# A change to a kernel

A Trainium2 kernel in Tile. Each change is traced through the code before it is run; then its result is given, and at the end why.

## The inputs

From the reference program:

~~~python
D_MODEL = 1024
BATCH = 1
SEQ = 256
DEPTH = 2
N_A = DEPTH // 2
N_B = DEPTH - N_A
CONV_W = 3
N_HEADS = 16
HEAD_DIM = D_MODEL // N_HEADS
ATT_DIM = N_HEADS * HEAD_DIM
MOBA_BLOCK = 256
MOBA_TOP_K = 3
Q_CHUNK = 128
N_BUCKETS = 32
MAX_EXACT = N_BUCKETS // 2
REL_MAX_DIST = 128
D_FF = 2816
FFN_CONV_W = 3
EPS = 1e-6
NEG = -1e30
kernel_name = "yoco_shortconv_moba_convglu"
_drawn_inputs = setup_inputs
def setup_inputs(seed: int = 0) -> dict:
    key = jax.random.key(seed)
    ks = jax.random.split(key, 20)
    f32 = jnp.float32
    nrm = lambda k, shape, sc: (jax.random.normal(k, shape, f32) * sc)
    gain = lambda k, shape: 1.0 + 0.05 * jax.random.normal(k, shape, f32)
    return {
        "x": jax.random.normal(ks[0], (BATCH, SEQ, D_MODEL), f32),
        "a_norm": gain(ks[1], (N_A, D_MODEL)),
        "a_w_in": nrm(ks[2], (N_A, D_MODEL, 3 * D_MODEL), D_MODEL ** -0.5),
        "a_conv": nrm(ks[3], (N_A, CONV_W, D_MODEL), CONV_W ** -0.5),
        "a_w_out": nrm(ks[4], (N_A, D_MODEL, D_MODEL), D_MODEL ** -0.5),
        "kv_norm": gain(ks[5], (D_MODEL,)),
        "w_k": nrm(ks[6], (D_MODEL, ATT_DIM), D_MODEL ** -0.5),
        "w_v": nrm(ks[7], (D_MODEL, ATT_DIM), D_MODEL ** -0.5),
        "b_norm": gain(ks[8], (N_B, D_MODEL)),
        "b_w_q": nrm(ks[9], (N_B, D_MODEL, ATT_DIM), D_MODEL ** -0.5),
        "b_w_o": nrm(ks[10], (N_B, ATT_DIM, D_MODEL), ATT_DIM ** -0.5),
        "rel_bias": nrm(ks[11], (N_BUCKETS, N_HEADS), 0.5),
        "f_norm": gain(ks[12], (DEPTH, D_MODEL)),
        "f_w_up": nrm(ks[13], (DEPTH, D_MODEL, 2 * D_FF), D_MODEL ** -0.5),
        "f_conv": nrm(ks[14], (DEPTH, FFN_CONV_W, 2 * D_FF), FFN_CONV_W ** -0.5),
        "f_conv_b": nrm(ks[15], (DEPTH, 2 * D_FF), 0.02),
        "f_w_down": nrm(ks[16], (DEPTH, D_FF, D_MODEL), D_FF ** -0.5),
        "final_norm": gain(ks[17], (D_MODEL,)),
    }
def setup_inputs(seed=0):
    import zlib
    import numpy as np
    out = dict(_drawn_inputs(seed))
    spreads = {}
    factors = {'kv_norm': 5.23, 'b_norm': 8.0, 'f_conv_b': 3.465}
    for name, (base, spread) in spreads.items():
        noise = np.random.default_rng([zlib.crc32(name.encode()), seed]).standard_normal(out[name].shape)
        drawn = base * np.exp(spread * noise) if base else spread * noise
        out[name] = __import__('jax').numpy.asarray(drawn.astype(out[name].dtype))
    for name, factor in factors.items():
        out[name] = (out[name] * factor).astype(out[name].dtype)
    return out
~~~

## The kernel

This version passes the check below.

~~~python
import math
from contextlib import ExitStack
import numpy as np
import concourse.bass as bass
import concourse.tile as tile
from concourse import mybir
from concourse._compat import with_exitstack
from concourse.masks import make_identity
F32 = mybir.dt.float32
F32R = mybir.dt.float32r
I32 = mybir.dt.int32
AF = mybir.ActivationFunctionType
OP = mybir.AluOpType
S = 256
D = 1024
KT = D // 128
NH = 16
FF = 2816
FJ = FF // 128
EPS = 1e-6
NEG = -1e30
N_BUCKETS = 32
MAX_EXACT = 16
REL_MAX_DIST = 128
BIG = 2 * KT * 128
SMALL = KT * 128
P_AN, P_KVN, P_BN, P_FN, P_FIN, P_CONV, P_FCW, P_FCB = 0, 8, 16, 24, 40, 48, 72, 336
P_ALL = 424
OUT_SHAPE = (S, D)
def f32(ap):
    return ap.bitcast(F32)
@with_exitstack
def yoco_kernel(ctx: ExitStack, tc: tile.TileContext, t: dict, out: bass.AP):
    nc = tc.nc
    V, A, G, PE = nc.vector, nc.scalar, nc.gpsimd, nc.tensor
    const = ctx.enter_context(tc.tile_pool(name="const", bufs=1))
    wpool = ctx.enter_context(tc.tile_pool(name="wpool", bufs=1))
    act = ctx.enter_context(tc.tile_pool(name="act", bufs=2))
    tmp = ctx.enter_context(tc.tile_pool(name="tmp", bufs=2))
    dram = ctx.enter_context(tc.tile_pool(name="dram", bufs=1, space=bass.MemoryType.DRAM))
    psum = ctx.enter_context(tc.tile_pool(name="psum", bufs=1, space=bass.MemoryType.PSUM))
    ctx.enter_context(tc.manual_schedule())
    HALVES = (slice(0, 256), slice(256, 512))
    RAW_BUFS = {"B": 3, "S": 3}
    by_tag = {"B": [], "S": []}
    ptr = {"B": [0, 0], "S": [0, 0]}
    class Unit:
        def __init__(self, src, n, slots=(0, 1, 2)):
            self.src, self.n, self.tag = src, n, "B" if n == BIG else "S"
            self.raw = self.hi = self.lo = None
            self.used = False
            mine = by_tag[self.tag]
            self.at = len(mine)
            last = {s: max([u.at for u in mine if u.slot == s], default=-1) for s in slots}
            self.slot = min(slots, key=lambda s: (last[s], s))
            self.prev = mine[last[self.slot]] if last[self.slot] >= 0 else None
            mine.append(self)
        def load(self, part=0, parts=1):
            if self.raw is None:
                self.raw = wpool.tile([128, self.n], F32, name="raw" + self.tag, bufs=RAW_BUFS[self.tag])
            c = slice(part * self.n // parts, (part + 1) * self.n // parts)
            nc.sync.dma_start(self.raw[:, c], self.src[:, c])
        def split_hi(self, part=0, parts=1):
            if self.hi is None:
                self.hi = wpool.tile([128, self.n], F32R, name=f"hi{self.tag}{self.slot}")
            c = slice(part * self.n // parts, (part + 1) * self.n // parts)
            A.activation(self.hi[:, c], self.raw[:, c], AF.Copy)
        def split_lo(self, part=0, parts=1):
            if self.lo is None:
                self.lo = wpool.tile([128, self.n], F32R, name=f"lo{self.tag}{self.slot}")
            c = slice(part * self.n // parts, (part + 1) * self.n // parts)
            V.tensor_sub(self.lo[:, c], self.raw[:, c], f32(self.hi[:, c]))
        def v(self, part, m):
            return part.rearrange("p (a m c) -> p a m c", m=m, c=self.n // (m * KT))
    def hi(tag, part=0, parts=1):
        n = ptr[tag][0]
        if n < len(by_tag[tag]) and (by_tag[tag][n].prev is None or by_tag[tag][n].prev.used):
            by_tag[tag][n].split_hi(part, parts)
            ptr[tag][0] += part == parts - 1
    def lo(tag, part=0, parts=1):
        n = ptr[tag][1]
        if n < len(by_tag[tag]) and by_tag[tag][n].hi is not None:
            by_tag[tag][n].split_lo(part, parts)
            if part == parts - 1:
                ptr[tag][1] += 1
                if n + RAW_BUFS[tag] < len(by_tag[tag]):
                    by_tag[tag][n + RAW_BUFS[tag]].load()
    MC = [Unit(t["w_mc"][j], BIG) for j in range(KT)]
    MB, MO = [], []
    for j in range(KT):
        MB.append(Unit(t["w_mb"][j], SMALL))
        if j >= 3:
            MO += [Unit(t["w_mo"][i], SMALL) for i in ((0, 1) if j == 3 else (j - 2,))]
    MO += [Unit(t["w_mo"][j], SMALL) for j in (KT - 2, KT - 1)]
    UP, DN = [None, None], [None, None]
    UP[0] = [Unit(t["w_up"][0, i], BIG) for i in range(FJ)]
    DN[0] = [Unit(t["w_dn"][0, i], SMALL) for i in range(FJ)]
    heads = [("v", 0), ("v", 1), ("v", 2)] + [("q", j) for j in range(KT)] + [("v", 3)]
    WH = {k: Unit(t["w_v" if k[0] == "v" else "w_qk"][k[1]], BIG, (0, 1)) for k in heads}
    WO = [Unit(t["w_o"][j], SMALL) for j in range(KT)]
    UP[1] = [Unit(t["w_up"][1, i], BIG, (0, 1) if i < 2 else (0, 1, 2)) for i in range(FJ)]
    DN[1] = [Unit(t["w_dn"][1, i], SMALL) for i in range(FJ)]
    ones = const.tile([128, 128], F32, name="ones")
    G.memset(ones, 1.0)
    each = const.tile([128, 192], F32R, name="each")[:, 48:176]
    warm = psum.tile([128, 512], F32, name="misc", bufs=1)
    for _ in range(10):
        PE.matmul(warm[:, :128], ones, ones, start=True, stop=True)
    first = const.tile([128, 1], F32, name="first")
    A.activation(first, ones[:, 0:1], AF.Copy)
    A.activation(each, ones, AF.Copy, scale=1.0 / D)
    xT = act.tile([128, KT, S], F32, name="xres", bufs=1)
    pk = const.tile([128, P_ALL], F32, name="pk")
    nc.scalar.dma_start(pk[:, :P_FCW], t["pk"][:, :P_FCW])
    for q in range(4):
        nc.sync.dma_start(xT[:, 2 * q:2 * q + 2, :], t["xT"][:, 2 * q:2 * q + 2, :])
        MC[0].load(q, 4)
        MB[0].load(q, 4)
    for q in range(4):
        MC[1].load(q, 4)
    MB[1].load()
    MC[2].load()
    for u in by_tag["S"][2:RAW_BUFS["S"]]:
        u.load()
    nc.sync.dma_start(pk[:, P_FCW:], t["pk"][:, P_FCW:])
    rb = tmp.tile([33, NH + 16], F32, name="rb", bufs=1)[:, :NH]
    ident = const.tile([128, 128], F32, name="ident")
    make_identity(nc, ident)
    def par(c, k=0):
        return pk[:, c + k:c + k + 1]
    def mm3(o, wh, wl, xh, xl, start, stop):
        PE.matmul(o, wh, xh, start=start, stop=False, skip_group_check=True)
        PE.matmul(o, wh, xl, start=False, stop=False, skip_group_check=True)
        PE.matmul(o, wl, xh, start=False, stop=stop, skip_group_check=True)
    def up_step(u, o, xh, xl, m, ks=range(KT), first=0, again=False):
        assert u.lo is not None
        wh, wl = u.v(u.hi, m), u.v(u.lo, m)
        for k in ks:
            h, lw = (xh.again, xl.again) if again and k == 0 else (xh[:, k, :], xl[:, k, :])
            for i in range(m):
                mm3(o[:, i, :], wh[:, k, i, :], wl[:, k, i, :], h, lw,
                    start=(k == first and i == 0), stop=(k == KT - 1))
        u.used = ks[-1] == KT - 1
    def down_bank(u, b, acc, hh, hl, first, last):
        for m in (2 * b, 2 * b + 1):
            mm3(acc[b][:, m % 2, :], u.hi[:, m * 128:(m + 1) * 128], u.lo[:, m * 128:(m + 1) * 128],
                hh, hl, start=(first and m % 2 == 0), stop=last)
    def token_bank(u, b, acc, hh, hl, first, last, c=slice(0, 512)):
        tok, f = slice(b // 2 * 128, b // 2 * 128 + 128), slice(b % 2 * 512 + c.start, b % 2 * 512 + c.stop)
        o = acc[b].rearrange("p a s -> p (a s)")[:, c]
        PE.matmul(o, hh[:, tok], u.hi[:, f], start=first, stop=False, skip_group_check=True)
        PE.matmul(o, hh[:, tok], u.lo[:, f], start=False, stop=False, skip_group_check=True)
        PE.matmul(o, hl[:, tok], u.hi[:, f], start=False, stop=last, skip_group_check=True)
    def down_step(u, acc, h, first=False, bank=down_bank):
        assert u.lo is not None
        for b in range(4):
            bank(u, b, acc, *h, first, False)
        u.used = True
    def down_last(u2, acc, h2, bank=down_bank):
        for b in range(4):
            for n in range(2):
                assert u2[n].lo is not None
                bank(u2[n], b, acc, *h2[n], False, n == 1)
        for u in u2:
            u.used = True
    def token_last(us, acc, hs):
        for u in us:
            assert u.lo is not None
        for n, u in enumerate(us):
            for b in (0, 1):
                token_bank(u, b, acc, *hs[n], False, n == len(us) - 1)
        for b in (2, 3):
            for n, u in enumerate(us):
                final = n == len(us) - 1
                if b == 3 and final:
                    for c in HALVES:
                        token_bank(u, b, acc, *hs[n], False, True, c)
                else:
                    token_bank(u, b, acc, *hs[n], False, final)
        for u in us:
            u.used = True
    def acc_bank():
        return psum.tile([128, 2, S], F32, name="acc", bufs=4)
    def up_bank():
        return psum.tile([128, 2, S], F32, name="up", bufs=3)
    def rev(a):
        return a[..., ::-1]
    def same(a):
        return a
    def shifted(pool, name, tag, rows, **kw):
        t = pool.tile([128, rows * S + 64], F32R, name=name, tag=tag, **kw)
        return t[:, 48:48 + rows * S].rearrange("p (k s) -> p k s", s=S)
    class Rows:
        def __init__(self, name, moved):
            t = act.tile([128, (KT + 1) * S + 64], F32R, name=name, tag=name)
            self.again = t[:, 32:32 + S]
            self.rows = t[:, 48 + S:48 + S + KT * S].rearrange("p (k s) -> p k s", s=S)
            self.moved = moved
        def __getitem__(self, i):
            return self.again[:, i[2]] if self.moved and i[1] == 0 else self.rows[i]
    def parts_tiles(moved=False):
        return Rows("xh", moved), Rows("xl", moved)
    def tile_0_again(xh, xl):
        A.activation(xh.again, f32(xh[:, 0, :]), AF.Copy)
        V.tensor_copy(xl.again, f32(xl[:, 0, :]))
    def split_act(src, n):
        h, lw = (tmp.tile([128, 384 + 64], F32R, name="s" + x, tag="z" + x, bufs=4)[:, 16:16 + n]
                 for x in "hl")
        return (h, lw), lambda: A.activation(h, src, AF.Copy), lambda: V.tensor_sub(lw, src, f32(h))
    def scaled_hi(x, gain, ks, xh, order=same):
        for k in ks:
            A.activation(xh[:, k, :], order(x[:, k, :]), AF.Identity, scale=par(gain, k))
    def scaled_lo(x, gain, ks, xh, xl, order=same):
        for k in ks:
            V.scalar_tensor_tensor(xl[:, k, :], order(x[:, k, :]), par(gain, k), f32(xh[:, k, :]),
                                   op0=OP.mult, op1=OP.subtract)
    def squares(x, sq, q):
        A.activation(sq[:, 2 * q:2 * q + 2, :], x[:, 2 * q:2 * q + 2, :], AF.Square)
    def sum_squares(sq, half, order=same):
        f = 4 * half
        V.tensor_add(sq[:, f:f + 2, :], sq[:, f:f + 2, :], sq[:, f + 2:f + 4, :])
        if half:
            V.tensor_add(sq[:, 0:2, :], sq[:, 0:2, :], sq[:, 4:6, :])
            V.tensor_add(sq[:, 2, :], order(sq[:, 0, :]), order(sq[:, 1, :]))
            parts, high, low = split_act(sq[:, 2, :], S)
            high()
            low()
            return parts
    def square_tile():
        return act.tile([128, KT, S], F32, name="sq", tag="oh", bufs=1)
    def boundary(acc, x, gain, order=same, moved=False):
        xh, xl = parts_tiles(moved)
        sq = square_tile()
        for q in range(5):
            if q < 4:
                V.tensor_add(x[:, 2 * q:2 * q + 2, :], acc[q], x[:, 2 * q:2 * q + 2, :])
                scaled_hi(x, gain, (2 * q, 2 * q + 1), xh, order)
            if q:
                scaled_lo(x, gain, (2 * q - 2, 2 * q - 1), xh, xl, order)
                squares(x, sq, q - 1)
        sum_squares(sq, 0)
        lo("B", 0, 2)
        parts = sum_squares(sq, 1, order)
        lo("B", 1, 2)
        return xh, xl, parts
    def rstd_rows(parts, n=0):
        ps = psum.tile([128, 512], F32, name="misc", bufs=1)
        PE.matmul(ps[:, :S], each, parts[0], start=True, stop=False, skip_group_check=True)
        PE.matmul(ps[:, :S], each, parts[1], start=False, stop=True, skip_group_check=True)
        r = act.tile([128, 2, S], F32, name="rr", bufs=1)
        w = tmp.tile([128, 2, S], F32, name="u", bufs=2)
        ms, a, y = w[:, 0, :], w[:, 1, :], r[:, n, :]
        V.tensor_scalar(ms, ps[:, :S], EPS, None, op0=OP.add)
        V.tensor_scalar(y.bitcast(I32), ms.bitcast(I32), -0.5, float(0x5F1FFFF9), op0=OP.mult, op1=OP.add)
        V.tensor_mul(a, y, y)
        V.scalar_tensor_tensor(a, a, -0.703952253, ms, op0=OP.mult, op1=OP.mult)
        V.scalar_tensor_tensor(y, a, 0.703952253 * 2.38924456, y, op0=OP.add, op1=OP.mult)
        V.tensor_mul(a, y, y)
        V.tensor_mul(a, a, ms)
        V.tensor_scalar(ms, a, 0.375, -1.25, op0=OP.mult, op1=OP.add)
        V.tensor_mul(a, ms, a)
        V.scalar_tensor_tensor(y, a, 1.875, y, op0=OP.add, op1=OP.mult)
        return r
    def column(y, c, out):
        V.tensor_tensor_reduce(tmp.tile([128, 128], F32, name="dg", tag="bias"), ident, y[:, c * 128:c * 128 + 128],
                               1.0, 0.0, OP.mult, OP.add, out)
    ext_d = dram.tile([NH, 384], F32, name="ext_d")
    def bias_load():
        nc.sync.dma_start(rb, t["rb"])
        hot = tmp.tile([33, 384], F32, name="hot", tag="sc", bufs=4)
        nc.sync.dma_start(hot, t["hot"])
        return hot
    def bias_table(hot):
        ps = up_bank().rearrange("p a s -> p (a s)")
        PE.matmul(ps[:NH, :384], rb, hot, start=True, stop=True)
        e = tmp.tile([NH, 384], F32, name="ext", tag="pr", bufs=4)
        A.activation(e, ps[:NH, :384], AF.Copy)
        nc.scalar.dma_start(ext_d, e)
    def bias_pair(j):
        b = tmp.tile([128, 2, S], F32, name="bias", tag="bias")
        nc.sync.dma_start(b, bass.AP(tensor=ext_d.tensor, offset=ext_d.offset + 2 * j * 384,
                                     ap=[[1, 128], [384, 2], [1, S]]))
        return b
    def tap(o, u, w, back):
        V.scalar_tensor_tensor(o[:, back:], u[:, :S - back], w, o[:, back:], op0=OP.mult, op1=OP.add)
    mc, mb, z = {}, {}, {}
    xh, xl = parts_tiles()
    mc[0], mb[0] = up_bank(), acc_bank()
    for q in range(4):
        scaled_hi(xT, P_AN, (2 * q, 2 * q + 1), xh)
        scaled_lo(xT, P_AN, (2 * q, 2 * q + 1), xh, xl)
        hi("B", q, 4)
        lo("B", q, 4)
        hi("S", q, 4)
        lo("S", q, 4)
        up_step(MC[0], mc[0], xh, xl, 2, (2 * q, 2 * q + 1))
        up_step(MB[0], mb[0], xh, xl, 1, (2 * q, 2 * q + 1))
    sq = square_tile()
    for q in range(4):
        hi("B", q, 4)
        squares(xT, sq, q)
        lo("B", q, 4)
        if q == 2:
            sum_squares(sq, 0)
    sq = sum_squares(sq, 1)
    tile_0_again(xh, xl)
    hi("S")
    lo("S")
    rr = None
    def mixer_a(j, fill=None):
        w = [par(P_CONV, 3 * j + n) for n in range(3)]
        m = tmp.tile([128, 2, S], F32, name="u", bufs=2)
        V.tensor_mul(m[:, 1, :], mc[j][:, 0, :], rr[:, 1, :])
        V.tensor_mul(m[:, 0, :], mc[j][:, 1, :], m[:, 1, :])
        o = tmp.tile([128, 2, S], F32, name="cv", bufs=2)
        A.activation(o[:, 0, :], m[:, 0, :], AF.Identity, scale=w[2])
        hi("B")
        if fill:
            lo(fill)
        tap(o[:, 0, :], m[:, 0, :], w[1], 1)
        tap(o[:, 0, :], m[:, 0, :], w[0], 2)
        V.tensor_mul(o[:, 1, :], o[:, 0, :], rr[:, 0, :])
        return o[:, 1, :]
    def mixer_b(j, o, fill=None):
        hid = tmp.tile([128, S], F32, name="hid", tag="pr", bufs=4)
        V.tensor_mul(hid, mb[j][:, 0, :], o)
        z[j], zh, zl = split_act(hid, S)
        zh()
        if fill:
            lo(fill)
        zl()
    mc[1] = acc_bank()
    up_step(MC[1], mc[1], xh, xl, 2, range(1, 7), first=1)
    rr = rstd_rows(sq)
    for q in range(4):
        hi("B", q, 4)
        lo("B", q, 4)
    hi("S")
    hi("B")
    up_step(MC[1], mc[1], xh, xl, 2, (0, 7), first=1, again=True)
    mb[1] = acc_bank()
    up_step(MB[1], mb[1], xh, xl, 1)
    mc[2] = up_bank()
    up_step(MC[2], mc[2], xh, xl, 2)
    A.activation(rr[:, 1, :], rr[:, 0, :], AF.Square)
    lo("S")
    mb[2] = psum.tile([128, 512], F32, name="misc", bufs=1).rearrange("p (a s) -> p a s", s=S)
    up_step(MB[2], mb[2], xh, xl, 1)
    for i in range(2):
        o = mixer_a(i, "B")
        hi("S")
        mixer_b(i, o, "S")
    hi("S")
    mc[3] = up_bank()
    up_step(MC[3], mc[3], xh, xl, 2)
    mixer_b(2, mixer_a(2, "S"))
    mb[3] = up_bank()
    up_step(MB[3], mb[3], xh, xl, 1)
    o = mixer_a(3, "B")
    hi("S")
    mixer_b(3, o, "S")
    acc = [acc_bank() for _ in range(4)]
    for i in range(2):
        down_step(MO[i], acc, z[i], first=(i == 0))
        hi("S")
        lo("S")
    for j in range(4, KT):
        mc[j] = up_bank()
        up_step(MC[j], mc[j], xh, xl, 2)
        o = mixer_a(j, "S")
        mb[j] = up_bank()
        up_step(MB[j], mb[j], xh, xl, 1)
        hi("S")
        mixer_b(j, o, "B" if j < KT - 1 else "S")
        if j < KT - 1:
            lo("S")
        if j == KT - 3:
            lo("B")
        down_step(MO[j - 2], acc, z[j - 2])
        hi("S")
        if j == KT - 1:
            lo("S")
    down_last(MO[KT - 2:], acc, [z[KT - 2], z[KT - 1]])
    xh, xl, sq = boundary(acc, xT, P_FN)
    hi("S")
    LAG = 3
    def ffn(layer, xh, xl, sq, bank=down_bank, between=None):
        ub, hd, low = {}, {}, {}
        up, dn = UP[layer], DN[layer]
        def conv(j, last=False):
            c0 = 2 * FJ * layer + j
            cw = [[par(P_FCW, 3 * (c0 + half * FJ) + n) for n in range(3)] for half in range(2)]
            u = tmp.tile([128, 2, S], F32, name="u", bufs=2)
            V.tensor_mul(u, ub[j], rr[:, 0:1, :].to_broadcast([128, 2, S]))
            if j:
                low[j - 1]()
            if not last:
                lo("B")
            o = tmp.tile([128, 2, S], F32, name="cv", bufs=2)
            for half in range(2):
                A.activation(o[:, half, :], u[:, half, :], AF.Identity, scale=cw[half][2],
                             bias=par(P_FCB, c0 + half * FJ))
            hi("B")
            for back in (1, 2):
                for half in range(2):
                    tap(o[:, half, :], u[:, half, :], cw[half][2 - back], back)
            return o
        def gate(j, o, last=False):
            sl = tmp.tile([128, S], F32, name="sl", tag="sc", bufs=4)
            hi("S")
            A.activation(sl, o[:, 0, :], AF.Silu)
            lo("S", 0, 1 + last)
            hid = tmp.tile([128, S], F32, name="hid", tag="pr", bufs=4)
            V.tensor_mul(hid, sl, o[:, 1, :])
            hd[j], zh, low[j] = split_act(hid, S)
            zh()
            if last:
                lo("S", 1, 2)
                low[j]()
        acc = None
        for i in range(FJ):
            ub[i] = up_bank()
            if i == 1:
                up_step(up[1], ub[1], xh, xl, 2, range(0, 4))
                rr = rstd_rows(sq)
                lo("S")
                A.activation(first, ones[:, 0:1], AF.Silu)
                up_step(up[1], ub[1], xh, xl, 2, range(4, 8))
                gate(0, conv(0))
            else:
                up_step(up[i], ub[i], xh, xl, 2)
            last = i == FJ - 1
            if i:
                o = conv(i, last)
                if not last:
                    gate(i, o)
            if i == 0 and between:
                between()
            if i >= LAG:
                if i == LAG:
                    acc = [acc_bank() for _ in range(4)]
                down_step(dn[i - LAG], acc, hd[i - LAG], first=(i == LAG), bank=bank)
            if last:
                gate(i, o, True)
            elif i == FJ - 2:
                hi("S")
                lo("S")
            if i == 0:
                hi("B")
        if bank is token_bank:
            token_last(dn[FJ - 3:], acc, [hd[j] for j in range(FJ - 3, FJ)])
        else:
            down_step(dn[FJ - 3], acc, hd[FJ - 3])
            down_last(dn[FJ - 2:], acc, [hd[FJ - 2], hd[FJ - 1]])
        return acc
    acc = ffn(0, xh, xl, sq)
    hot = bias_load()
    xvh, xvl, sq = boundary(acc, xT, P_KVN, rev)
    xqh, xql = parts_tiles()
    vs = wpool.tile([128, 2, D], F32, name="vs", tag="hiB2")
    oh = None
    ol = shifted(act, "ol", "ol", KT, bufs=1)
    vb, qb, qs, sb, pr, pt, ps_, ob, bias = {}, {}, {}, {}, {}, {}, {}, {}, {}
    rr, ycol = None, tmp.tile([128, 8], F32, name="nw")
    def v_step(n, ks=range(KT)):
        u = WH["v", n]
        assert u.lo is not None
        wh, wl = u.v(u.hi, 1), u.v(u.lo, 1)
        for k in ks:
            for c in range(2):
                tok = slice(c * 128, (c + 1) * 128)
                o = vb[n][:, c, :]
                PE.matmul(o, xvh[:, k, tok], wh[:, k, 0, :], start=(k == 0 and c == 0), stop=False,
                          skip_group_check=True)
                PE.matmul(o, xvh[:, k, tok], wl[:, k, 0, :], start=False, stop=False, skip_group_check=True)
                PE.matmul(o, xvl[:, k, tok], wh[:, k, 0, :], start=False, stop=(k == KT - 1),
                          skip_group_check=True)
        u.used = ks[-1] == KT - 1
    def v_out(n):
        cols = slice(n * 256, (n + 1) * 256)
        A.activation(vs[:, 0, cols], vb[n][:, 0, :], AF.Identity, scale=ycol[:, 0:1])
        V.tensor_scalar(vs[:, 1, cols], vb[n][:, 1, :], ycol[:, 1:2], None, op0=OP.mult)
    def qk_step(j, ks=range(KT)):
        u = WH["q", j]
        assert u.lo is not None
        wh, wl = u.v(u.hi, 2), u.v(u.lo, 2)
        for k in ks:
            mm3(qb[j][:, 0, :], wh[:, k, 0, :], wl[:, k, 0, :], xqh[:, k, :], xql[:, k, :],
                start=(k == 0), stop=(k == KT - 1))
            mm3(qb[j][:, 1, :], wh[:, k, 1, :], wl[:, k, 1, :], xvh[:, k, :], xvl[:, k, :],
                start=False, stop=(k == KT - 1))
        u.used = ks[-1] == KT - 1
    def qk_out(j):
        qs[j] = tmp.tile([128, 2, S], F32, name="u", bufs=2)
        V.tensor_mul(qs[j], qb[j], rr)
    PAIRS = ((0, 1), (2, 3))
    CHUNKS = ((0, slice(0, 256), slice(0, 256)), (1, slice(256, 384), slice(0, 128)))
    def flat(bank):
        return bank.rearrange("p a s -> p (a s)")
    def score_place(h, n):
        p, e = h // 2, h % 2
        return (e, slice(p * 256, p * 256 + 256)) if n == 0 else (2 + e, slice(p * 128, p * 128 + 128))
    def place(h, n):
        return (h // 2, slice(h % 2 * 256, h % 2 * 256 + 256)) if n == 0 else (2, slice(h * 128, h * 128 + 128))
    def scores(g):
        a, b, c = (flat(acc_bank()) for _ in range(3))
        sb[g] = [a, b, psum.tile([128, 512], F32, name="misc", bufs=1), c]
        for n, tok, ks in ((0, slice(128, 256), slice(0, 256)), (1, slice(0, 128), slice(128, 256))):
            for p in range(2):
                q = qs[2 * g + p]
                for e in range(2):
                    i, cols = score_place(2 * p + e, n)
                    d = slice(e * 64, (e + 1) * 64)
                    PE.matmul(sb[g][i][:, cols], q[d, 0, tok], q[d, 1, ks], start=(p == 0), stop=True,
                              skip_group_check=True)
    def softmax(g, p):
        st = tmp.tile([128, 16], F32, name="st", bufs=4)
        sc, mine = {}, {}
        for h in PAIRS[p]:
            sc[h] = tmp.tile([128, 384], F32, name="sc", tag="sc", bufs=4)
            pr[g, h] = tmp.tile([128, 384], F32, name="pr", tag="pr", bufs=4)
            for n, cols, bc in CHUNKS:
                b, at = score_place(h, n)
                mine[h, n] = h % 2 * 2 + n
                V.tensor_tensor_reduce(sc[h][:, cols], sb[g][b][:, at], bias[2 * g + p][:, h % 2, bc], 1.0, 3.0e38,
                                       OP.add, OP.min, st[:, mine[h, n]:mine[h, n] + 1])
        def exps():
            for h in PAIRS[p]:
                for n, cols, _ in CHUNKS:
                    i = mine[h, n]
                    A.activation(pr[g, h][:, cols], sc[h][:, cols], AF.Exp, scale=-1.0, bias=st[:, i:i + 1],
                                 accum_out=st[:, 4 + i:5 + i])
        def finish():
            V.reciprocal(st[:, 8:12], st[:, 4:8])
            for h in PAIRS[p]:
                for n, cols, _ in CHUNKS:
                    i = mine[h, n]
                    V.tensor_scalar(pr[g, h][:, cols], pr[g, h][:, cols], st[:, 8 + i:9 + i], None, op0=OP.mult)
        return exps, finish
    def transposes(g, banks):
        pt[g] = banks
        for p in range(2):
            for h in PAIRS[p]:
                b, at = place(h, 0)
                PE.transpose(banks[b][:, at.start:at.start + 128], pr[g, h][:, 256:384], ident)
                PE.transpose(banks[b][:, at.start + 128:at.stop], pr[g, h][:, 128:256], ident)
        for h in range(4):
            PE.transpose(banks[2][:, place(h, 1)[1]], pr[g, h][:, 0:128], ident)
    def pt_out(g):
        ps_[g] = [tmp.tile([128, 512], F32, name="pT", tag=tag, bufs=4) for tag in ("zh", "zh", "zl")]
        A.activation(ps_[g][0], pt[g][0], AF.Copy)
        V.tensor_copy(ps_[g][1], pt[g][1])
        A.activation(ps_[g][2], pt[g][2], AF.Copy)
    def pv(g, bank):
        o = ob[g] = bank()
        for p in range(2):
            for c, q in ((1, slice(0, 256)), (0, slice(128, 256))):
                for e in range(2):
                    f = (2 * g + p) * 128 + e * 64
                    b, cols = place(2 * p + e, 1 - c)
                    PE.matmul(o[e * 64:e * 64 + 64, p, q], vs[:, c, f:f + 64], ps_[g][b][:, cols],
                              start=(p == 0 and c == 1), stop=(c == 0), skip_group_check=True)
    def o_out(g):
        j = slice(2 * g, 2 * g + 2)
        A.activation(oh[:, j, :], ob[g], AF.Copy)
        V.tensor_sub(ol[:, j, :], ob[g], f32(oh[:, j, :]))
    class Held:
        used = False
    next(u for u in UP[1] if u.slot == 2).prev = Held
    fin = {}
    exps = {}
    def group(g):
        if g:
            transposes(g - 1, [flat(acc_bank()) for _ in range(3)])
        qk_out(2 * g + 1)
        if g:
            pt_out(g - 1)
        scores(g)
        if g:
            pv(g - 1, up_bank)
        hi("B")
        for p in range(2):
            exps[p], fin[p] = softmax(g, p)
        exps[0]()
        if g:
            A.activation(oh[:, 2 * g - 2:2 * g, :], ob[g - 1], AF.Copy)
        exps[1]()
        lo("B")
        if g:
            V.tensor_sub(ol[:, 2 * g - 2:2 * g, :], ob[g - 1], f32(oh[:, 2 * g - 2:2 * g, :]))
        fin[0]()
    for kind, n in heads:
        if kind == "v":
            vb[n] = acc_bank() if n < 3 else up_bank()
            if n == 1:
                v_step(1, range(0, 4))
                bias_table(hot)
                rr = rstd_rows(sq, 1)
                for c in range(2):
                    column(rr[:, 1, :], c, ycol[:, c:c + 1])
                v_step(1, range(4, 8))
                oh = shifted(act, "oh", "oh", KT, bufs=1)
            elif n == 2:
                v_step(2)
                A.activation(rr[:, 0, :], rev(rr[:, 1, :]), AF.Copy, scale=-0.125)
                for j in range(2):
                    bias[j] = bias_pair(j)
            else:
                v_step(n)
            if n == 0:
                scaled_hi(xT, P_BN, range(0, 6), xqh)
                hi("B")
                scaled_hi(xT, P_BN, range(6, 8), xqh)
                lo("B")
            elif n == 1:
                scaled_lo(xT, P_BN, range(0, 4), xqh, xql)
                hi("B")
                lo("B")
                scaled_lo(xT, P_BN, range(4, 8), xqh, xql)
                v_out(0)
            elif n == 2:
                hi("B")
                lo("B")
                v_out(1)
                v_out(2)
                A.activation(first, ones[:, 0:1], AF.Exp)
            else:
                v_out(3)
        else:
            qb[n] = up_bank()
            qk_step(n)
            if n % 2:
                group(n // 2)
                for j in (n + 1, n + 2):
                    if j < KT:
                        bias[j] = bias_pair(j)
            else:
                qk_out(n)
                if n:
                    fin[1]()
                hi("B")
                lo("B")
                if n:
                    hi("S")
                    lo("S")
    fin[1]()
    def wo(j):
        down_step(WO[j], acc, (oh[:, j, :], ol[:, j, :]), first=(j == 0))
        if j < 5:
            hi("S")
            lo("S")
    acc = [acc_bank() for _ in range(4)]
    wo(0)
    wo(1)
    transposes(3, [flat(up_bank()), flat(up_bank()), psum.tile([128, 512], F32, name="misc", bufs=1)])
    pt_out(3)
    hi("B")
    lo("B")
    wo(2)
    pv(3, up_bank)
    o_out(3)
    Held.used = True
    for j in range(3, KT - 2):
        wo(j)
        if j == 3:
            hi("B")
    down_last(WO[KT - 2:], acc, [(oh[:, j, :], ol[:, j, :]) for j in (KT - 2, KT - 1)])
    xh, xl, sq = boundary(acc, xT, P_FN + KT, moved=True)
    hi("S")
    xt = act.tile([128, 4, 512], F32, name="xt", tag="ol", bufs=1)
    gb = act.tile([128, D], F32, name="gb", tag="xl")
    y = act.tile([128, 4, 512], F32, name="y", tag="xh")
    nc.sync.dma_start(gb, t["gf"].to_broadcast([128, D]))
    def turn():
        for b in range(4):
            ps = acc_bank().rearrange("p a s -> p (a s)")
            for m in range(4):
                k = b % 2 * 4 + m
                PE.transpose(ps[:, m * 128:(m + 1) * 128], xT[:, k, b // 2 * 128:b // 2 * 128 + 128], ident)
            A.activation(xt[:, b, :], ps, AF.Copy)
    acc = ffn(1, xh, xl, sq, token_bank, turn)
    w = tmp.tile([128, 16], F32, name="nl", bufs=1)
    def gain(b):
        return gb[:, b % 2 * 512:b % 2 * 512 + 512]
    def total(b, n, c=slice(0, 512)):
        V.tensor_add(xt[:, b, c], acc[b].rearrange("p a s -> p (a s)")[:, c], xt[:, b, c])
        A.activation(tmp.tile([128, 512], F32, name="junk", tag="u")[:, c], xt[:, b, c], AF.Square,
                     scale=D ** -0.5, accum_out=w[:, n:n + 1])
    def gained(b, c=slice(0, 512)):
        V.tensor_mul(y[:, b, c], xt[:, b, c], gain(b)[:, c])
    def rstd(n, last, r):
        G.tensor_add(w[:, r:r + 1], w[:, last:last + 1], w[:, n:n + 1])
        G.tensor_tensor(w[:, r:r + 1], w[:, r:r + 1], w[:, 7:8], op=OP.pow)
    def give(b, eng, c=slice(0, 512)):
        f = b % 2 * 512
        eng.dma_start(out[b // 2 * 128:b // 2 * 128 + 128, f + c.start:f + c.stop], y[:, b, c])
    G.memset(w[:, 7:8], -0.5)
    total(0, 0)
    G.tensor_scalar(w[:, 0:1], w[:, 0:1], EPS, None, op0=OP.add)
    total(1, 1)
    rstd(0, 1, 2)
    gained(0)
    gained(1)
    total(2, 3)
    G.tensor_scalar(w[:, 3:4], w[:, 3:4], EPS, None, op0=OP.add)
    gained(2)
    for b in (0, 1):
        A.activation(y[:, b, :], y[:, b, :], AF.Identity, scale=w[:, 2:3])
        give(b, nc.sync)
    for n, c in enumerate(HALVES):
        total(3, 4 + n, c)
    G.tensor_scalar(w[:, 3:4], w[:, 4:5], w[:, 3:4], None, op0=OP.add)
    rstd(3, 5, 6)
    gained(3)
    r = w[:, 6:7]
    A.activation(y[:, 2, HALVES[0]], y[:, 2, HALVES[0]], AF.Identity, scale=r)
    V.tensor_scalar(y[:, 3, :], y[:, 3, :], r, None, op0=OP.mult)
    give(3, nc.sync)
    V.tensor_scalar(y[:, 2, HALVES[1]], y[:, 2, HALVES[1]], r, None, op0=OP.mult)
    give(2, nc.scalar)
def _buckets():
    n = np.arange(S)
    large = MAX_EXACT + (np.log(np.maximum(n, 1).astype(np.float32) / np.float32(MAX_EXACT))
                         / np.float32(math.log(REL_MAX_DIST / MAX_EXACT))
                         * np.float32(N_BUCKETS - MAX_EXACT)).astype(np.int32)
    return np.where(n < MAX_EXACT, n, np.minimum(large, N_BUCKETS - 1))
def _hot():
    b = _buckets()
    h = np.zeros((33, 384), np.float32)
    for i in range(384):
        d = min(i - 127, S - 1)
        h[b[d] if d >= 0 else 32, i] = -1.0
    return h
def _lay_out(i):
    a = {k: np.asarray(v) for k, v in i.items()}
    c = np.ascontiguousarray
    kpc = lambda w: w.reshape(KT, 128, -1)
    cols = lambda v: v.reshape(-1, 128).T
    r = {}
    r["xT"] = c(a["x"][0].T.reshape(KT, 128, S).transpose(1, 0, 2))
    win = kpc(a["a_w_in"][0]).reshape(KT, 128, 3, KT, 128)
    r["w_mc"] = c(win[:, :, 1:3].transpose(3, 1, 0, 2, 4)).reshape(KT, 128, BIG)
    r["w_mb"] = c(win[:, :, 0].transpose(2, 1, 0, 3)).reshape(KT, 128, SMALL)
    r["w_mo"] = c(a["a_w_out"][0].reshape(KT, 128, D))
    up = a["f_w_up"].reshape(2, KT, 128, 2, FJ, 128)
    r["w_up"] = c(up.transpose(0, 4, 2, 1, 3, 5)).reshape(2, FJ, 128, BIG)
    r["w_dn"] = c(a["f_w_down"].reshape(2, FJ, 128, D))
    r["w_v"] = c(kpc(a["w_v"]).reshape(KT, 128, 4, 256).transpose(2, 1, 0, 3)).reshape(4, 128, BIG)
    qk = np.stack([kpc(a["b_w_q"][0]).reshape(KT, 128, KT, 128), kpc(a["w_k"]).reshape(KT, 128, KT, 128)], 3)
    r["w_qk"] = c(qk.transpose(2, 1, 0, 3, 4)).reshape(KT, 128, BIG)
    r["w_o"] = c(a["b_w_o"][0].reshape(KT, 128, D))
    r["pk"] = c(np.concatenate([
        cols(a["a_norm"][0]), cols(a["kv_norm"]), cols(a["b_norm"][0]),
        cols(a["f_norm"].reshape(-1)), cols(a["final_norm"]),
        a["a_conv"][0].reshape(3, KT, 128).transpose(2, 1, 0).reshape(128, -1),
        a["f_conv"].reshape(2, 3, 2 * FJ, 128).transpose(3, 0, 2, 1).reshape(128, -1),
        a["f_conv_b"].reshape(4 * FJ, 128).T], 1))
    r["gf"] = c(a["final_norm"].reshape(1, D))
    r["rb"] = c(np.concatenate([a["rel_bias"], np.full((1, NH), NEG, np.float32)], 0))
    r["hot"] = _hot()
    return r
def kernel(**inputs):
    import concourse.bacc as _bacc
    from concourse.bass_utils import run_bass_kernel_spmd as _run
    arrays = _lay_out(inputs)
    nc = _bacc.Bacc("TRN2", target_bir_lowering=False, num_devices=1, dynamic_dma_scratch_size=2048)
    t = {n: nc.dram_tensor(n, v.shape, mybir.dt.from_np(v.dtype), kind="ExternalInput").ap()
         for n, v in arrays.items()}
    out = nc.dram_tensor("out", OUT_SHAPE, F32, kind="ExternalOutput").ap()
    with tile.TileContext(nc) as tc:
        yoco_kernel(tc, t, out)
    r = _run(nc, [arrays], core_ids=[0])
    return np.asarray(r.results[0]["out"]).reshape(1, S, D)
~~~

## The check

Each version is built for the chip and then run in the instruction-level simulator with its race detector on. The run must end, and the outputs must be finite and agree with the reference within bounds. A version can fail by a data race, a semaphore race, a deadlock, NaN or inf, wrong values, a read of memory that it has not written, or a refusal by the build. The simulator fills memory that was never written with NaN and refuses most reads of bytes that still belong to an earlier tile. Tile gives a tile its slot at its first write; tiles of one tag take their slots in the order in which the code first writes them, while other ready work may be reordered; a deadlock over slots is found when the kernel is built. The race detector takes semaphore waits and drains, with what follows from them, as order. Queue order serves between TensorE's matmuls and transposes, except in the row-tile case below; on another engine it does not order a compute instruction's write after an earlier compute instruction's read, whatever the distance. It also counts as data races, when nothing orders them, two engines on one PSUM bank and 32-partition quadrant, reads included; two matmuls from different row tiles of one tiling mode into one bank and quadrant; and two Pool instructions in which different Q7 cores both read or both write the same 16 partitions, the cores being counted from each operand's start partition. A wait on an engine's compute instruction covers its earlier compute instructions. Most reads of SBUF or PSUM bytes last written under another tensor's name are refused, padding included.

## Change 1, to the kernel above

~~~diff
--- before.py
+++ after.py
@@ -262,7 +262,7 @@
         V.scalar_tensor_tensor(y, a, 1.875, y, op0=OP.add, op1=OP.mult)
         return r
     def column(y, c, out):
-        V.tensor_tensor_reduce(tmp.tile([128, 128], F32, name="dg", tag="bias"), ident, y[:, c * 128:c * 128 + 128],
+        V.tensor_tensor_reduce(tmp.tile([128, 128], F32, name="dg", tag="sc", bufs=4), ident, y[:, c * 128:c * 128 + 128],
                                1.0, 0.0, OP.mult, OP.add, out)
     ext_d = dram.tile([NH, 384], F32, name="ext_d")
     def bias_load():
@@ -330,14 +330,17 @@
             lo(fill)
         zl()
     mc[1] = acc_bank()
-    up_step(MC[1], mc[1], xh, xl, 2, range(1, 7), first=1)
-    rr = rstd_rows(sq)
+    up_step(MC[1], mc[1], xh, xl, 2, range(1, 8), first=1)
+    MC[1].used = False
     for q in range(4):
+        if q == 2:
+            rr = rstd_rows(sq)
         hi("B", q, 4)
         lo("B", q, 4)
     hi("S")
     hi("B")
-    up_step(MC[1], mc[1], xh, xl, 2, (0, 7), first=1, again=True)
+    up_step(MC[1], mc[1], xh, xl, 2, (0,), first=1, again=True)
+    MC[1].used = True
     mb[1] = acc_bank()
     up_step(MB[1], mb[1], xh, xl, 1)
     mc[2] = up_bank()
@@ -596,8 +599,6 @@
                 v_step(1, range(0, 4))
                 bias_table(hot)
                 rr = rstd_rows(sq, 1)
-                for c in range(2):
-                    column(rr[:, 1, :], c, ycol[:, c:c + 1])
                 v_step(1, range(4, 8))
                 oh = shifted(act, "oh", "oh", KT, bufs=1)
             elif n == 2:
@@ -617,12 +618,13 @@
                 hi("B")
                 lo("B")
                 scaled_lo(xT, P_BN, range(4, 8), xqh, xql)
-                v_out(0)
             elif n == 2:
                 hi("B")
                 lo("B")
-                v_out(1)
-                v_out(2)
+                for c in range(2):
+                    column(rr[:, 1, :], c, ycol[:, c:c + 1])
+                for i in range(3):
+                    v_out(i)
                 A.activation(first, ones[:, 0:1], AF.Exp)
             else:
                 v_out(3)
~~~

### Trace

1. The diff, hunk by hunk.
 - `column`: the scratch tile `dg` [128,128] F32 moves from tag "bias" (2 slots) to tag "sc" (`bufs=4`).
 - Mixer start: the first `MC[1]` call covers k=1..7 instead of 1..6, and `MC[1].used` is set by hand. The second call covers k=0 alone. `rstd_rows(sq)` is emitted after quarters 0 and 1 of the `hi/lo("B", q, 4)` loop. Touched: one "acc" bank, the "misc" bank, tag "u", tile `rr`.
 - Head v1: the two `column` calls leave.
 - Heads v1 and v2: `v_out(0)` leaves v1. In v2, two columns and then `v_out(0..2)` follow `hi("B")`, `lo("B")`. Touched: `ycol`, `vs` (tag "hiB2"), `vb[0]`.

2. Slots of "sc". Its users are `sl` [128,256], `hot` [33,384] and `sc` [128,384], so a slot is 1536 bytes. `dg` needs 512 bytes, so nothing grows. The order of first writes around the change is: the `sl` tiles of `ffn(0)`, `hot`, dg0, dg1, then four `sc` tiles per group. Could a dg hold a slot for ever? Nothing reads a dg, so its release follows its own VectorE write. `hot` is released by the matmul in `bias_table`, which is emitted in v1 and waits for the two DMAs and an "up" bank, behind the earlier matmuls on TensorE. Group 0 wants four slots, all released by finished instructions. No cycle.

3. Stale bytes in "sc". After dg, the slot goes to an `sc` tile. `CHUNKS` writes columns 0:256 and 256:384 before `exps` reads them. In `ffn(1)`, `sl` is written over all 256 columns and read over the same. The dg bytes are never read under another name. Closed.

4. Slots of "bias". Its only users are now the `bias_pair` tiles. bias[0] and bias[1] take both slots in v2; bias[2] and bias[3], issued after `group(0)`, wait for group 0's softmax reads. Did the old dg supply an order that the DMA out of `ext_d` needs? The write is `nc.scalar.dma_start(ext_d, e)`. The old dg depended on `rr`, hence on the "misc" matmuls and a VectorE chain, none of which waits for that DMA to complete. The order therefore comes from the tracked access to `ext_d`, and that is untouched. The largest offset in a pair is 127+384+255=766, inside two rows (768), so the read stays in rows 2j and 2j+1.

5. The accumulation in `mc[1]`. First call, `range(1, 8), first=1`: at k=1, i=0, `start=True` on the first of three matmuls clears the bank's bits and overwrites half 0. At i=1 the bits are clear, so half 1 is overwritten. k=2..6 add. At k=7, `stop=(k == KT - 1)` is True on the last matmul of each half. Second call, `(0,)` with `first=1`: `start` is False since 0 != 1, and `stop` is False. So three matmuls per half add after the stop flag. Does the stop end the accumulation? The Trainium skill's PSUM page states that `last_mm` behaves like 0x0 and that the bits stay set until the next `first_mm` over that bank. Hence k=0 adds to the sum of 1..7. Every matmul passes `skip_group_check=True`, so the group check is not asked for.

6. Could another start fall into that bank between the calls? The only TensorE instructions between them are the two matmuls of `rstd_rows` into "misc", a different bank. All eight k terms are counted once: 1..7, then 0 from `again`. `tile_0_again` writes `xh.again` and `xl.again` (columns 32:288) before the second call, clear of the rows starting at 304. Only the order of summation changes, which is fp32 rounding. Values hold.

7. The `used` flags. Old: False after `range(1, 7)`, True after `(0, 7)`. New: True from the call, then `MC[1].used = False` with no `hi` in between. The second call sets False (`ks[-1]` is 0), and the next line sets True. The loop and the `hi("B")` after it see False, as before. The loop splits MC[2] (slot 2, `prev` None), and the `hi("B")` after it takes MC[3] (slot 0, `prev` MC[0], used). Both go through with the same parts. `ptr["B"]` and the later loads keep their sequence.

8. The data of k=7 in the first call. `xh[:, 7, :]` and `xl[:, 7, :]` are written at q=3 of the first loop. MC[1]'s quarter 3 of `hi` and `lo` is written at q=3 of the loop with `squares`. All of these precede the call, so the reads have writers.

9. The place of `rstd_rows`. On VectorE: lo q0, lo q1, rstd chain, lo q2, lo q3. The chain waits for the "misc" matmuls, which stand behind MC[1] k=1..7 on TensorE. Those wait on MC[1]'s splits and on `sq`, all earlier on VectorE and ScalarE. MC[2]'s remaining quarters are needed only by `up_step(MC[2])`, which is later. No cycle. "misc" goes warm, rstd, mb[2]; "u" gets the rstd tile before `mixer_a`; `rr` is first used by the Square activation after the loop. Tag order is unchanged.

10. Held banks after `v_out(0)` moves. vb[0], vb[1] and vb[2] take three of the four "acc" banks. Until `v_out(0)`, TensorE wants `v_step(1)`, an "up" bank in `bias_table`, "misc", and `v_step(2)`. None needs a fourth or fifth "acc" bank. `scores(0)` asks for three: one is free, two wait for v_outs emitted before it, which depend only on v_steps 0..2 and the columns. No deadlock.

11. `vs` and "hiB2". Its first write is now in v2 instead of v1. The WH units and UP[1][0..1] use slots 0 and 1. The first slot-2 unit of UP[1] has `prev = Held`, and `Held.used` becomes True only after `pv(3)`. So no hiB2 weight tile is written ahead of `vs`. The first reader of `vs` is `pv(0)` in `group(1)`. Closed.

12. The columns beside their readers. `rr[:, 1, :]` is still the rstd row; the ScalarE write with `-0.125` goes to `rr[:, 0, :]` only. `ycol` columns 0 and 1 are written before any v_out in the new text. The new closeness matters: `column(…, 1, …)` on VectorE is followed at once by `v_out(0)`, whose `V.tensor_scalar` reads `ycol[:, 1:2]` as a pointer scalar. The Trainium skill's VectorE page warns that such a statistic is read stale without a semaphore. Here `out` is a declared output of the reduce, and Tile records read-after-write on the same engine too; `V.reciprocal(st[:, 8:12], …)` followed by a `tensor_scalar` with `st[:, 8 + i:9 + i]` relies on the same tracked wait. The ScalarE reader of column 0 gets a cross-engine wait.

13. Operand legality. `dg`, `ident` and `rr` start at partition 0 and all are in SBUF, so there is no quadrant mismatch. In `v_out`, ScalarE and VectorE read two halves of one PSUM bank; same-bank accesses of two engines within a tensor are serialised by Tile, and three such pairs in a row change nothing in that.

14. Weighing. No fault survives. The riskiest new accesses are the adds of k=0 into `mc[1]` after the stop at k=7, closed by `start=(k == first and i == 0)` being False there with the written bits still set, and the pointer-scalar read of `ycol[:, 1:2]` directly behind its writer, closed by tracked dependencies. A remaining small risk is a check on accumulation after stop, which `skip_group_check=True` argues against. The forecast is that the version passes.

Verdict before the run: it passes the check (chance of passing: 91 in 100).

### Result

The version passed the check. It also gave the right result on a Trainium2 chip.

## Why change 1 passed

A near version deadlocked:

~~~text
DeadlockException: Deadlock detected!
Tile dg_3808 (needed by I-3809, InstCustomDveAnt from kernel.py::265) is waiting for a slot of tag 'bias' of pool 'tmp' (bufs=2); all of that tag's slots are held by bias_3798, bias_3800.
Tile rawB_3874 (needed by I-3875, InstDMACopy from kernel.py::62) is waiting for a slot of tag 'rawB' (without tag= or offset=, a tile's tag is its name) of pool 'wpool' (bufs=3); all of that tag's slots are held by rawB_3662, rawB_3742, rawB_3806.
If the tiles on a line above must be live at the same time, raise bufs= for their tag or give some of them another tag.
  line 771, in kernel: with tile.TileContext(nc) as tc:
~~~

From that version to this one:

~~~diff
--- before.py
+++ after.py
@@ -263,5 +263,5 @@
         return r
     def column(y, c, out):
-        V.tensor_tensor_reduce(tmp.tile([128, 128], F32, name="dg", tag="bias"), ident, y[:, c * 128:c * 128 + 128],
+        V.tensor_tensor_reduce(tmp.tile([128, 128], F32, name="dg", tag="sc", bufs=4), ident, y[:, c * 128:c * 128 + 128],
                                1.0, 0.0, OP.mult, OP.add, out)
     ext_d = dram.tile([NH, 384], F32, name="ext_d")
@@ -332,4 +332,5 @@
     mc[1] = acc_bank()
     up_step(MC[1], mc[1], xh, xl, 2, range(1, 8), first=1)
+    MC[1].used = False
     for q in range(4):
         if q == 2:
~~~

The place that could most easily have broken is the scratch tile of `column`. The columns now come in head v2, after `bias[j] = bias_pair(j)` has run for j = 0 and 1. Those two tiles fill tag "bias" (2 slots), and their readers are the `V.tensor_tensor_reduce` calls of `softmax(0, p)`, which come after v2.

The near version kept `dg` in tag "bias". Its message shows `dg_3808` waiting while `bias_3798` and `bias_3800` hold both slots. Those slots need group 0's softmax, which the code places after the columns on the same engine. Tiles of one tag are first written in code order, so `dg_3808` cannot go ahead of the two bias tiles, and `manual_schedule()` keeps the softmax behind the columns on VectorE, so no slot comes free. The `rawB_3874` line is likely a consequence: the `lo` splits that release raw tiles come later on VectorE.

Here `tag="sc", bufs=4` puts `dg` among tiles whose readers are all emitted earlier: `sl` is read in `gate`, and `hot` by the matmul in `bias_table`. Nothing reads a `dg`, so its own write is its last use.

`MC[1].used = False` prevents nothing here. The `hi("B")` calls before the second step ask only about MC[2], whose `prev` is None, and MC[3], whose `prev` is the used MC[0].

The late k = 0 adds hold because `start` is False there and, by the Trainium skill's PSUM page, `last_mm` leaves the bits set.

The trace in hindsight. The forecast was right. Step 2 decided it: every earlier holder of an "sc" slot is released by finished work, and "Nothing reads a dg". Step 4 supplied the other half, that bias[0] and bias[1] "take both slots in v2", without saying that a `dg` in that tag would block. Step 7 correctly found the `used` flag without effect before the second call.

Recounted: 1536 and 512 bytes, offset 766, columns 32:288 against rows from 304, three of four "acc" banks.

The result settles the doubt in step 14 about a check on adding after stop. The chip run also gave the right result with those adds and with the `ycol[:, 1:2]` read directly behind its writer.

To carry over. When a block that writes a scratch tile moves later in the code, list which tiles hold its tag's slots at the new place, and if they fill all of them, check that the last reader of at least one is not kept behind the scratch write, as `manual_schedule()` kept the softmax behind the columns on VectorE.
